# A change to a kernel

A Trainium2 kernel in raw Bass. Each change is traced through the code before it is run; then its result is given, and at the end why.

## The inputs

From the reference program:

~~~python
D_MODEL = 1024
BATCH = 1
SEQ = 256
DEPTH = 2
GRID_W = 64
N_Q_HEADS = 8
N_KV_HEADS = 2
HEAD_DIM = 64
Q_BLOCK = 128
ROPE_THETA = 10000.0
ATTN_WIDTH = N_Q_HEADS * HEAD_DIM
KV_WIDTH = N_KV_HEADS * HEAD_DIM
SGU_GROUPS = 8
SGU_WIDTH = 512
SGU_GROUP_DIM = SGU_WIDTH // SGU_GROUPS
SGU_CHUNK = 128
Q_END = ATTN_WIDTH
K_END = Q_END + KV_WIDTH
V_END = K_END + KV_WIDTH
Z_END = V_END + 2 * SGU_WIDTH
GA_END = Z_END + D_MODEL
IN_COLS = GA_END + D_MODEL
N_EXPERTS = 64
TOP_K = 8
N_GROUPS = 8
TOPK_GROUPS = 4
EXPERT_FF = 256
SHARED_FF = 256
ROUTED_SCALE = 2.5
MOE_BLOCK = 128
ALPHA = (2 * DEPTH) ** 0.25
BETA = (8 * DEPTH) ** -0.25
D_A = D_MODEL // 2
HEAD_A = 64
N_HEADS_A = D_A // HEAD_A
LORA_DECAY = 64
LORA_ICLR = 64
LORA_GATE = 128
N_DIR = 2
C_RWKV = 3 * D_A + N_DIR * LORA_DECAY + N_DIR * LORA_ICLR + LORA_GATE
RWKV_SPLITS = [D_A, 2 * D_A, 3 * D_A, 3 * D_A + N_DIR * LORA_DECAY,
               3 * D_A + N_DIR * LORA_DECAY + N_DIR * LORA_ICLR]
def setup_inputs(seed=0):
    out = dict(first_inputs(seed))
    for name, value in second_inputs(seed + 1).items():
        if name != "x":
            out[name + "_2"] = value
    return out
def setup_inputs(seed=0):
    import zlib
    import numpy as np
    out = dict(_drawn_inputs(seed))
    spreads = {}
    factors = {'q_scale': 8.0,
     'k_scale': 8.0,
     'sgu_ln_g': 7.632,
     'sgu_ln_b': 8.0,
     'b_spatial': 8.0,
     'norm_ffn1_2': 3.84,
     'k_k_2': 27.564,
     'ln_x_g_2': 24.168,
     'ln_x_b_2': 20.463,
     'q_gain_2': 5.321,
     'k_gain_2': 5.486,
     'subln_g_2': 14.353,
     'norm_ffn2_2': 5.274}
    for name, (base, spread) in spreads.items():
        noise = np.random.default_rng([zlib.crc32(name.encode()), seed]).standard_normal(out[name].shape)
        drawn = base * np.exp(spread * noise) if base else spread * noise
        out[name] = __import__('jax').numpy.asarray(drawn.astype(out[name].dtype))
    for name, factor in factors.items():
        out[name] = (out[name] * factor).astype(out[name].dtype)
    return out
~~~

## The kernel

This version passes the check below. Parts that the changes do not touch are left out, as marked.

~~~python
import math
from contextlib import ExitStack
import numpy as np
import concourse.bass as bass
from concourse import mybir
from concourse.alu_op_type import AluOpType as ALU
ACT = mybir.ActivationFunctionType
F32 = mybir.dt.float32
F32R = mybir.dt.float32r
AX = mybir.AxisListType.X
P = 128
D = 1024
S = 256
DT = D // P
MT = S // P
DEPTH = 2
BANK = 512
HD = 64
QH, KVH = 8, 2
QW, KVW = QH * HD, KVH * HD
QKW = QW + KVW
# ... lines 22 to 32 left out
MODS = ADA // P
ROWS = MODS + SG + DT
RW = 512
RT = RW // P
LORA = 64
CRW = 3 * RW + 4 * LORA + P
# ... lines 39 to 43 left out
CH = 64
# ... lines 45 to 55 left out
B_SLOTS, B_W = 4, 2048
NEG = -3.0e38
TAKEN = -3.3e38
def spread(ap, axis, n):
    a = ap.unsqueeze(axis)
    shape = list(a.shape)
    shape[axis] = n
    return a.broadcast_to(shape)
class Banks:
# ... lines 65 to 69 left out
    def take(self, key, bank):
        assert key not in self.uses, key
        self.uses[key] = (bank, self.count[bank])
        self.count[bank] += 1
    def claim(self, pe, key):
        b, n = self.uses[key]
        assert self.claims[b] == n, key
        self.claims[b] += 1
        if n:
            pe.wait_ge(self.freed[b], n)
        return self.t[b]
    def fill(self, ins, key):
        ins.then_inc(self.filled[self.uses[key][0]], 1)
    def read(self, eng, key):
        b, n = self.uses[key]
        eng.wait_ge(self.filled[b], n + 1)
        return self.t[b]
    def free(self, ins, key):
        ins.then_inc(self.freed[self.uses[key][0]], 1)
    def evacuated(self, eng, key):
        b, n = self.uses[key]
        eng.wait_ge(self.freed[b], n + 1)
# ... lines 92 to 101 left out
class Splits:
    def __init__(self, nc, ctx, prefix):
        self.nc, self.ctx, self.prefix, self.twins = nc, ctx, prefix, {}
    def buffer(self, name, shape):
        at = self.nc.sbuf_base
        plain = self.ctx.enter_context(self.nc.sbuf_tensor(self.prefix + name, shape, F32))
        self.twin(plain[:], name, at)
        return plain
    def part(self, name, arena, at, lo, n):
        view = arena[:, lo:lo + n]
        self.twin(view, name, at + 4 * lo)
        return view
    def twin(self, view, name, at):
        assert at % 32 == 0
        n = 1
        for w in view.shape[1:]:
            n *= w
# ... lines 119 to 126 stand in the diff
        return self(ap).bitcast(F32)
def first_block(nc, a, x_tok, consts):
    with ExitStack() as ctx:
        def sb(name, shape):
            return ctx.enter_context(nc.sbuf_tensor("f_" + name, shape, F32))
        parts_of = Splits(nc, ctx, "f_")
        def sem(name):
            return ctx.enter_context(nc.semaphore("f_" + name))
        def kept(name):
            return consts["kept_sem"]("f_" + name)
        ident, cosr, sinr, jlt = consts["ident"], consts["cos"], consts["sin"], consts["jlt"]
        assert nc.sbuf_base == consts["ring_at"]
        ringA = parts_of.buffer("ringA", [P, A_SLOTS, A_W])
        ringB = parts_of.buffer("ringB", [P, B_SLOTS, B_W])
        hT = parts_of.buffer("hT", [P, DT, S])
        ARENA = 16384
        arena_at = nc.sbuf_base
        arena = sb("arena", [P, ARENA])
# ... lines 145 to 148 left out
        hid = parts_of.buffer("hid", [P, 2, BANK])
        hid_high = parts_of.buffer("hid_high", [P, 2, BANK])
        rows = sb("rows", [DEPTH * ROWS, P])
        cols = sb("cols", [P, DEPTH * ROWS])
        mod = sb("mod", [P, MODS])
        modp1 = sb("modp1", [P, MODS])
# ... lines 155 to 163 left out
        def part(n):
            at[0] += n
            assert at[0] <= ARENA, at
            return arena[:, at[0] - n:at[0]]
        tmp = part(2560)
        p_tok = part(MT * TOKC).rearrange("p (m c) -> p m c", m=MT)
        gates = part(2 * DT * S).rearrange("p (t s) -> p t s", s=S)
        turned = part(2304)
        qT = part(4 * S).rearrange("p (t s) -> p t s", s=S)
        kT = part(KVH * S).rearrange("p (t s) -> p t s", s=S)
        wsT = part(SG * P).rearrange("p (g i) -> p g i", g=SG)
        oaT = part(4 * S).rearrange("p (t s) -> p t s", s=S)
# ... lines 176 to 181 left out
        u0, v0 = QKW + KVW, QKW + KVW + SGU
# ... lines 183 to 185 left out
        place_of = arena[:, 1152:1152 + MT * TURN_COLS].rearrange("p (m e) -> p m e", m=MT)
        code_of = parts_of.part("code_of", arena, arena_at, 1344, MT * TURN_COLS).rearrange("p (m e) -> p m e", m=MT)
        weight_of, nth = [router[:, n, :].rearrange("p (m e) -> p m e", m=MT) for n in (6, 8)]
        unused = arena[:, 1536:1537]
        rows_of = nc.alloc_sbuf_tensor_at("f_rows_of", [P, 2 * PAIRS], mybir.dt.int32, offset=arena_at + 4 * 2368)
        row_in, row_out = [rows_of[:, n * PAIRS:(n + 1) * PAIRS] for n in range(2)]
        silu_t = arena[:, 1600:1856]
        h_tok = arena[:, 1856:2112].rearrange("p (k q) -> p k q", k=2)
# ... lines 194 to 200 stand in the diff
        picked = arena[:, 12288:14336].rearrange("p (b k s) -> p b k s", b=2, k=DT)
        y_sum = arena[:, 14336:16384].rearrange("p (m c) -> p m c", m=MT)
        y_back = [ringA[:, 3, h * 2048:(h + 1) * 2048] for h in range(2)] + [ringB[:, j, :] for j in range(B_SLOTS)]
        ada_rows = hid_high[:, 0, :]
        y_weight = small[:, 208:208 + MT * TOPK]
# ... lines 206 to 211 left out
        sums = hid_high
        late_sums, late_part = [lnp[:, h, :].rearrange("p (b c) -> p b c", b=2) for h in range(2)]
        sgu_ln = silu_g
        s_go = kept("layer_cleared")
        left = kept("layer_left")
        names = ["a_slot0", "a_slot1", "a_slot2", "a_slot3", "b_slot0", "b_slot1", "b_slot2",
# ... lines 218 to 224 stand in the diff
        each = {n: sem(n) for n in names}
        nums = [s.num for s in each.values()]
        cleared = range(min(nums), max(nums) + 1)
        assert len(cleared) == len(nums) and s_go.num not in cleared
        params_landed, ln1_landed, ln2_landed = kept("params_landed"), kept("ln1_landed"), kept("ln2_landed")
# ... lines 230 to 237 left out
        std_ready, x_ready, codes_ready = each["std_ready"], each["x_ready"], each["codes_ready"]
        dve_steps, h_stored, h_rows_dve = each["dve_steps"], each["h_stored"], each["h_rows_dve"]
        mask_ready, places_ready, spilled = each["mask_ready"], each["places_ready"], each["spilled"]
        columns_ready, chosen_ready = each["columns_ready"], each["chosen_ready"]
        shared_hidden, shared_done, sel_ready = each["shared_hidden"], each["shared_done"], each["sel_ready"]
# ... lines 243 to 248 stand in the diff
        per_slot = 16 * PAIRS // 3
        spill_a, spill_b = [[kept(f"spill_{r}{j}") for j in range(4)] for r in "ab"]
        n_spilled = SPILL_COLS // 4
        arrived = each["arrived"]
        rows_landed = each["rows_landed"]
# ... lines 254 to 256 left out
        def plan(l):
            banks = Banks(psum, filled, freed)
            for b in range(4):
                banks.take(("xT", b), b)
            if l == 0:
                banks.take("cols", 5)
                banks.take(("ada rows", 0), 4)
                banks.take(("ada cols", 0), 5)
            gemm = [("q", 0), ("q", 1), ("kv", 0), ("kv", 1), ("u", 0), ("u", 1), ("v", 0), ("v", 1)]
            for n, key in enumerate(gemm):
                banks.take(key, n % 4)
            banks.take("rest ada", 1)
# ... lines 269 to 322 left out
            if l == 0:
                banks.take(("ada rows", 1), 2)
                banks.take(("ada cols", 1), 3)
# ... lines 326 to 329 left out
        def statics(slots, first, n):
            return sum(1 for t in range(n % slots, n + 1, slots) if t < first or not spills((t - first) // 2))
        def spill_pairs(b):
            return sum(1 for c in range(b) if spills(c))
        def columns(b):
            return E + 2 * spill_pairs(b) if spills(b) else 2 * (b - spill_pairs(b))
# ... lines 336 to 342 stand in the diff
        a_in = [stream.index(("in", c)) for c in range(n_in)]
        a_first, a_wa = third, len(stream)
        assert stream[a_first] == ("in", 0)
        a_wb, a_out, a_shared = a_wa + 1, a_wa + 2, a_wa + 4
        a_exp = a_shared + 1
        last_use = {a_in[c]: (name, 1) for c, name in enumerate(("q", "kv", "u", "v"))}
        last_use |= {a_in[4 + c]: ("gates", 2 * c + 1) for c in range(4)}
        last_use |= {a_wa: ("branch", DT - 1), a_wb: ("branch", DT - 1), a_out: ("out", 0, 1),
                     a_out + 1: ("out", 1, 1), a_shared: ("u", "shared")}
        def slotA(n):
            return ringA[:, n % A_SLOTS, :]
        def slotB(n):
            return ringB[:, n % B_SLOTS, :]
        def rows8(ap):
            return ap.rearrange("p (k c) -> p k c", k=DT)
# ... lines 358 to 362 left out
        def ada_place(l, c):
            return rows8(arena[:, 2560:2560 + A_W] if l and c == 3 else slotA(c))
        def a_count(n):
            return statics(A_SLOTS, a_exp, n) - (2 if n % A_SLOTS == a_first % A_SLOTS else 1)
        def a_filled(eng, n, l):
            if n == a_first:
# ... lines 369 to 374 stand in the diff
            eng.nop().then_inc(left, 1)
        def on_all(src):
            return src.unsqueeze(0).broadcast_to([P] + list(src.shape))
        def sync(sp):
            for l in range(DEPTH):
                banks = layer_banks[l]
                def slot_free(n):
# ... lines 382 to 384 left out
                    elif old >= third:
                        c = stream[old][1]
# ... lines 387 to 389 left out
                def load(n, dst, src):
                    slot_free(n)
                    half = dst.shape[1] // 2
                    for h in range(2):
                        sp.dma_start(dst[:, h * half:(h + 1) * half], src[:, h * half:(h + 1) * half]
                                     ).then_inc(a_landed[n % A_SLOTS], 16)
                def load_ada(n, c):
                    load(n, rows8(slotA(n)),
                         a["w_ada"][l, :, c * 512:(c + 1) * 512].rearrange("(k p) c -> p k c", p=P))
                def row(dst, src):
                    sp.dma_start(dst, src).then_inc(rows_landed, 16)
                def early_ada(l, c):
                    dst = ada_place(l, c)
                    src = a["w_ada"][l, :, c * 512:(c + 1) * 512].rearrange("(k p) c -> p k c", p=P)
                    for h in range(2):
                        sp.dma_start(dst[:, h * 4:(h + 1) * 4], src[:, h * 4:(h + 1) * 4]).then_inc(ada_landed[c], 16)
# ... lines 406 to 414 left out
                def first_columns(l, n):
                    dst = rows8(slotA(n))[:, :, 0:QW]
                    src = a["w_in"][l, :, 0:QW].rearrange("(k p) c -> p k c", p=P)
                    for h in range(2):
                        sp.dma_start(dst[:, h * 4:(h + 1) * 4], src[:, h * 4:(h + 1) * 4]).then_inc(in_ahead, 16)
                if l == 0:
                    slot_free(a_first)
                    first_columns(0, a_first)
                for n, (kind, c) in enumerate(stream):
                    if n <= a_first:
                        continue
                    if kind == "ada":
                        load_ada(n, c)
                    else:
                        w = edges[c + 1] - edges[c]
                        load(n, rows8(slotA(n))[:, :, 0:w],
# ... lines 431 to 498 left out
                sp.wait_ge(y_room, 1)
# ... lines 500 to 511 left out
        def gpsimd(pool):
            for l in range(DEPTH):
                banks = layer_banks[l]
                def param(dst, src):
                    pool.dma_start(dst, src).then_inc(params_landed, 16)
# ... lines 517 to 544 left out
                def fetch(dst, name, turn, landed):
                    i = turn - E
                    pool.indirect_dma_start(
                        out=dst, out_offset=None, in_=a[name].rearrange("l e (p k) c -> (l e p) (k c)", p=P),
                        in_offset=bass.IndirectOffsetOnAxis(ap=chosen[:, i:i + 1], axis=0),
                        bounds_check=DEPTH * E * P - 1, oob_is_err=False).then_inc(landed, 16)
# ... lines 551 to 568 left out
                pool.wait_ge(chosen_ready, 1)
# ... lines 570 to 590 left out
        def tensor(pe):
            mm = nc.tensor.matmul
            turn = nc.tensor.transpose
            def landed(n):
                a_filled(pe, n, l)
# ... lines 596 to 635 left out
            def find_rows(b):
                ps = banks.claim(pe, ("row", b))
                pe.wait_ge(sel_ready, b + 1)
# ... lines 639 to 693 left out
            pe.wait_ge(consts["landed"], consts["count"])
            pe.wait_ge(consts["x_landed"], 32)
            for l in range(DEPTH):
# ... lines 697 to 701 left out
                to_features("xT", x_tok, 4)
                def ada_columns(c):
                    if c == 2 * third:
                        banks.claim(pe, "rest ada")
                    ps = banks.t[banks.uses["rest ada"][0]]
# ... lines 707 to 712 left out
                    if c == n_ada - 1:
                        banks.fill(last, "rest ada")
                    else:
                        last.then_inc(late_used if late else early_used, 1)
                def gate_columns(g):
                    w = rows8(slotA(a_in[4 + g // 2]))
                    if g % 2 == 0:
                        landed(a_in[4 + g // 2])
                    ps = banks.claim(pe, ("gates", g))
                    o = 2 * (g % 2) * P
                    banks.fill(hidden(ps, w[:, :, o:o + 2 * P]), ("gates", g))
# ... lines 724 to 740 stand in the diff
                    if g == 1:
                        ada_columns(8)
                ada_columns(4)
                pe.wait_ge(params_landed, l * n_params + n_params)
                for g in range(2):
# ... lines 746 to 770 left out
                for h in range(QH + 1):
# ... lines 772 to 782 left out
                    if h:
# ... lines 784 to 792 left out
                        if g % 2:
                            key = ("oT", g // 2)
                            ps = banks.claim(pe, key)
                            for t in range(MT):
                                for r in (g - 1, g):
                                    o, kv = (r % 2) * HD, QKW + (r // (QH // KVH)) * HD
# ... lines 799 to 851 left out
                pe.wait_ge(mask_ready, 1)
# ... lines 853 to 865 left out
                pe.wait_ge(places_ready, 1)
# ... lines 867 to 871 left out
                pe.wait_ge(spilled, 1)
# ... lines 873 to 884 left out
                pe.wait_ge(shared_hidden, 1)
                shared_down(0)
                banks.evacuated(pe, "turned")
                pe.wait_ge(columns_ready, 1)
# ... lines 889 to 917 left out
        def scalar(act):
            f = nc.scalar.activation
            def roots(n, width):
                act.wait_ge(var_ready, n)
                f(small[:, 32:32 + width], small[:, 0:width], ACT.Sqrt).then_inc(std_ready, 1)
            def modulate(name, bank, shift, scale):
                ps = banks.read(act, (name, bank))
                for t in range(2):
                    j = 2 * bank + t
                    last = f(hT[:, j, :], ps[:, t * S:(t + 1) * S], ACT.Identity,
                             bias=mod[:, shift + j:shift + j + 1], scale=modp1[:, scale + j:scale + j + 1])
# ... lines 929 to 934 stand in the diff
                         lambda ps: ps[:, :].rearrange("p (k s) -> p k s", k=4))
            for l in range(DEPTH):
                banks = layer_banks[l]
                if l == 0:
                    take("cols", cols[:, :], lambda ps: ps[:, 0:DEPTH * ROWS])
# ... lines 940 to 950 stand in the diff
                for name, c0 in (("u", u0), ("v", v0)):
                    for m in range(MT):
                        take((name, m), p_tok[:, m, c0:c0 + SGU], lambda ps: ps[:, :], ACT.Gelu)
                roots(2, MT)
                def take_gates(g):
# ... lines 956 to 959 left out
                for g in range(3):
                    dst = kT if g == 2 else qT[:, 2 * g:2 * g + 2, :]
                    take(("qkT", g), dst, lambda ps: ps[:, :].rearrange("p (t s) -> p t s", t=2))
                for h in range(QH + 1):
                    if 1 <= h <= 4:
                        take_gates(3 + h)
                    if h < QH:
# ... lines 967 to 970 left out
                        for m in range(MT):
                            last = f(prob[:, h % 2, m, :], ps[:, m * S:(m + 1) * S], ACT.Exp,
                                     bias=small[:, 104 + 2 * (h % 2) + m:105 + 2 * (h % 2) + m],
                                     scale=HD ** -0.5,
# ... lines 975 to 987 left out
                for b in range(2):
                    modulate("x2T", b, 3 * DT, 4 * DT)
                for m in range(MT):
                    ps = banks.read(act, ("x_tok", 2 * m))
                    banks.free(f(h_rows[:, m, :, 0:64].rearrange("p k s -> p s k"),
                                 ps[:, :].rearrange("p (s k) -> p s k", k=DT), ACT.Copy), ("x_tok", 2 * m))
# ... lines 994 to 1006 left out
                        ps = banks.read(act, ("up", b))
                        f(silu_t, ps[:, 0:FF], ACT.Silu).then_inc(silu_ready, 1)
                    if b + 2 < PAIRS:
                        take_picked(b + 2)
# ... lines 1011 to 1016 stand in the diff
            tt, ts, red = v.tensor_tensor, v.tensor_scalar, v.tensor_reduce
            dve.wait_ge(consts["landed"], consts["count"])
            dve.wait_ge(consts["x_landed"], 32)
            v.memset(one[:, :], 1.0)
            for l in range(DEPTH):
                banks = layer_banks[l]
                step = Chain(dve, dve_steps)
                def modulate(name, bank, shift, scale):
                    ps = banks.read(dve, (name, bank))
                    for t in range(2):
                        j = 2 * bank + t
                        last = ts(hT[:, j, :], ps[:, t * S:(t + 1) * S], modp1[:, scale + j:scale + j + 1],
                                  mod[:, shift + j:shift + j + 1], ALU.mult, ALU.add)
                    banks.free(last, (name, bank))
                def select(b):
# ... lines 1032 to 1034 left out
                    out = parts_of(sel[:, b % 3, :, :]).rearrange("p m (j s) -> p m j s", j=2)
                    tt(out, spread(spread(iota_cap, 1, 2), 1, MT), spread(place_of[:, :, c:c + 2], 3, CAP),
                       ALU.is_equal).then_inc(sel_ready, 1)
                def take_rows(b):
                    ps = banks.read(dve, ("row", b))
                    halves = [(slice(j * CAP, (j + 1) * CAP), slice(j, j + 1)) for j in range(2)]
                    for o, j in halves:
                        last = ts(unused[o, :], ps[o, j], 0.0, no_row[o, :], ALU.is_equal, ALU.mult)
# ... lines 1043 to 1047 left out
                    ts(row_in[:, b:b + 1], row_out[:, b:b + 1], 3, None, ALU.logical_shift_right).then_inc(row_ready, 1)
# ... lines 1049 to 1060 left out
                def norm_x(n, landed, done, src):
# ... lines 1062 to 1068 left out
                    ts(small[:, 0:MT], mv[:, :, 1], 1e-5, None, ALU.add).then_inc(var_ready, 1)
                    dve.wait_ge(std_ready, n)
                    step(v.reciprocal(small[:, 64:64 + MT], small[:, 32:32 + MT]))
                    for m in range(MT):
                        last = ts(x_tok[:, m, :], src[:, m, :], mv[:, m, 0:1], small[:, 64 + m:65 + m],
                                  ALU.subtract, ALU.mult)
                    step(last)
                    dve.wait_ge(landed, l * 32 + 32)
# ... lines 1077 to 1084 left out
                def sum_chunk(c):
                    n = a_ada[c]
                    a_filled(dve, n, l)
                    sums_free(dve, c)
                    w, out = rows8(slotA(n)), sums[:, c % 2, :]
                    last = ts(out, w[:, 0, :], cond[:, 0:1], None, ALU.mult)
# ... lines 1091 to 1094 left out
                def take_early(l):
                    ps = banks.read(dve, ("ada cols", l))
                    found = ps[:, :].rearrange("p (j c r) -> p j c r", j=4, c=4)[:, :, :, 0]
                    n = 4 * third
                    banks.free(tt(mod[:, 0:n].rearrange("p (c j) -> p j c", j=4), found,
                                  cols[:, ROWS * l:ROWS * l + n].rearrange("p (c j) -> p j c", j=4), ALU.add),
                               ("ada cols", l))
                    banks.evacuated(dve, ("ada cols", l))
                    ts(modp1[:, 0:n], mod[:, 0:n], 1.0, None, ALU.add).then_inc(early_mod, 1)
                    dve.wait_ge(early_mod, l + 1)
                def take_mod():
                    c0, c1 = 4 * third, MODS
                    ps = banks.read(dve, "rest ada")
                    banks.free(tt(mod[:, c0:c1], ps[:, 0:c1 - c0], cols[:, ROWS * l + c0:ROWS * l + c1], ALU.add), "rest ada")
                    banks.evacuated(dve, "rest ada")
                    ts(modp1[:, c0:c1], mod[:, c0:c1], 1.0, None, ALU.add).then_inc(mod_ready, 1)
                    dve.wait_ge(mod_ready, 1)
# ... lines 1112 to 1118 stand in the diff
                dve.wait_ge(params_landed, l * n_params + n_params)
                qn = tmp[:, 0:MT * QKW].rearrange("p (m c) -> p m c", m=MT)
                for m in range(MT):
                    last = tt(qn[:, m, :], p_tok[:, m, 0:QKW], p_tok[:, m, 0:QKW], ALU.mult)
                step(last)
                step(red(small[:, 64:64 + MT * NH], tmp[:, 0:MT * QKW].rearrange("p (h d) -> p h d", d=HD),
                         AX, ALU.add))
                ts(small[:, 0:MT * NH], small[:, 64:64 + MT * NH], 1.0 / HD, 1e-6, ALU.mult, ALU.add
# ... lines 1127 to 1141 left out
                for m in range(MT):
                    even, odd = qh[:, m, :, 0::2], qh[:, m, :, 1::2]
                    c, s = spread(cosr[:, m, :], 1, NH), spread(sinr[:, m, :], 1, NH)
                    for n, (x, y) in enumerate(((even, c), (odd, s), (even, s), (odd, c))):
# ... lines 1146 to 1148 left out
                    tt(out[:, :, 0::2], parts[0], parts[1], ALU.subtract)
# ... lines 1150 to 1164 left out
                ts(small[:, 0:MT], mv[:, :, 1], 1e-5, None, ALU.add).then_inc(var_ready, 1)
                dve.wait_ge(std_ready, 2)
                step(v.reciprocal(small[:, 64:64 + MT], small[:, 32:32 + MT]))
                for m in range(MT):
                    last = ts(v_ln[:, m, :], p_tok[:, m, v0:v0 + SGU], mv[:, m, 0:1], small[:, 64 + m:65 + m],
                              ALU.subtract, ALU.mult)
# ... lines 1171 to 1272 left out
                dve.nop().then_inc(mask_ready, 1)
# ... lines 1274 to 1284 left out
                dve.nop().then_inc(places_ready, 1)
# ... lines 1286 to 1294 left out
                dve.nop().then_inc(spilled, 1)
# ... lines 1296 to 1300 left out
                dve.nop().then_inc(shared_hidden, 1)
# ... lines 1302 to 1304 left out
                banks.free(v.tensor_copy(spill[:, 3:4], ps[0:E, 0:1]), "before")
# ... lines 1306 to 1309 left out
                v.scalar_tensor_tensor(counts, since, 1.0, one_of, ALU.add, ALU.mult).then_inc(columns_ready, 1)
# ... lines 1311 to 1316 left out
                dve.nop().then_inc(chosen_ready, 1)
# ... lines 1318 to 1375 left out
                dve.nop().then_inc(y_room, 1)
# ... lines 1377 to 1390 left out
def second_block(nc, a, x_tok, consts):
    with ExitStack() as ctx:
        def sb(name, shape):
            return ctx.enter_context(nc.sbuf_tensor("s_" + name, shape, F32))
        parts_of = Splits(nc, ctx, "s_")
        def sem(name):
            return ctx.enter_context(nc.semaphore("s_" + name))
# ... lines 1398 to 1410 left out
        hT = parts_of.buffer("hT", [P, DT, S])
        ARENA = 29072
        arena_at = nc.sbuf_base
        arena = sb("arena", [P, ARENA])
# ... lines 1415 to 1435 left out
        def view(lo, n, dims=None, **kw):
# ... lines 1437 to 1439 left out
        ringB = parts_of.part("ringB", arena, arena_at, 0, B_SLOTS * B_W).rearrange("p (b c) -> p b c", b=B_SLOTS)
# ... lines 1441 to 1445 left out
        hid_high = parts_of.part("hid_high", arena, arena_at, 24576, 1024).rearrange("p (b c) -> p b c", b=2)
        hT_high = parts_of.part("hT_high", arena, arena_at, 25600, 2048).rearrange("p (t s) -> p t s", s=S)
        hT_low = parts_of.part("hT_low", arena, arena_at, 20480, 2048).rearrange("p (t s) -> p t s", s=S)
# ... lines 1449 to 1503 left out
        each = {n: sem(n) for n in names}
# ... lines 1505 to 1508 left out
        assert sorted(n for part in cleared for n in part) == runs
# ... lines 1510 to 1617 left out
        a_in = a_at + 3
# ... lines 1619 to 1629 left out
        def slotA(n):
            return ringA[:, slot_of[n], :]
        def a_filled(eng, n, l):
            if n < slots_A:
                eng.wait_ge(consts["up_ahead"][n], 32 * l + 32)
            else:
                eng.wait_ge(a_landed[slot_of[n]], 32 * (slot_of[:n + 1].count(slot_of[n]) - 1))
        def rows8(ap):
            return ap.rearrange("p (k c) -> p k c", k=DT)
        def slotB(n):
            return ringB[:, n % B_SLOTS, :].rearrange("p (k c) -> p k c", k=2)
        MIX = 7
        def mix_chunk(c):
            width = 512 if c < MIX - 1 else CRW - 1536
# ... lines 1644 to 1650 left out
        def sync(sp):
            for l in range(DEPTH):
# ... lines 1653 to 1686 left out
                def row(dst, src):
                    sp.dma_start(dst, src).then_inc(rows_landed, 16)
# ... lines 1689 to 1711 left out
                for c in range(2):
                    dst = rows8(w_out[c])
# ... lines 1714 to 1730 left out
                for part in cleared:
                    sp.sem_clear(part)
                sp.nop().then_inc(s_go, 1)
        n_params = 16 * 10
        def gpsimd(pool):
            for dst, name in ((masks[:, :, :], "masks"), (dist[:, :, :], "dist"), (heads1[:, :], "heads"),
                              (headsel[:, :, :], "headsel")):
                pool.dma_start(dst, a["const_" + name]).then_inc(tables_landed, 16)
            for l in range(DEPTH):
                banks = layer_banks[l]
                def param(dst, src):
                    pool.dma_start(dst, src).then_inc(params_landed, 16)
# ... lines 1743 to 1755 left out
        def tensor(pe):
            mm = nc.tensor.matmul
            turn = nc.tensor.transpose
            def landed(n):
                a_filled(pe, n, l)
# ... lines 1761 to 1839 left out
            for l in range(DEPTH):
# ... lines 1841 to 1848 left out
                for c in range(3):
                    pe.wait_ge(mix_low, c + 1)
                    w, high = mix_chunk(c)
# ... lines 1852 to 1860 left out
                for g in range(8):
                    if g % 2 == 0:
                        pe.wait_ge(mix_low, 3 + g // 2 + 1)
                    w, high = mix_chunk(3 + g // 2)
# ... lines 1865 to 2098 left out
        def scalar(act):
            f = nc.scalar.activation
            root_count = [0]
            def roots(width):
                root_count[0] += 1
                act.wait_ge(var_ready, root_count[0])
                f(small[:, 32:32 + width], small[:, 0:width], ACT.Sqrt).then_inc(std_ready, 1)
# ... lines 2106 to 2109 left out
            def split_up(k, s):
# ... lines 2111 to 2114 left out
                f(parts_of(highA[:, s % 2, :]), slotA(n), ACT.Copy).then_inc(highA_ready, 1)
            def split_down(k, s):
# ... lines 2117 to 2120 left out
                f(parts_of(highB[:, s % 2, :]), ringB[:, s % B_SLOTS, :], ACT.Copy).then_inc(highB_ready, 1)
            def mix_up(c):
                a_filled(act, a_at + c, l)
                banks.read(act, ("u", 0, STEPS - 2 + c) if c < 2 else ("at", c - 2, 1) if c < 5 else ("rw", 2 * (c - 5) + 1))
                w, high = mix_chunk(c)
                f(parts_of(high), w, ACT.Copy).then_inc(mix_high, 1)
            def norm(k, at):
# ... lines 2128 to 2140 left out
                for b in range(2):
                    key = ("xT", k, b)
                    ps = banks.read(act, key)
                    for t in range(2):
                        j = 2 * b + t
                        f(hT[:, j, :], ps[:, t * S:(t + 1) * S], ACT.Copy, scale=cols[:, at + j:at + j + 1])
                        last = f(parts_of(hT_high[:, j, :]), ps[:, t * S:(t + 1) * S], ACT.Copy,
                                 scale=cols[:, at + j:at + j + 1])
# ... lines 2149 to 2157 left out
            for l in range(DEPTH):
# ... lines 2159 to 2171 left out
                dst = [rkv[:, t, :] for t in range(12)] + [low[:, t, :] for t in range(3)]
# ... lines 2173 to 2210 left out
                for d in range(2):
# ... lines 2212 to 2214 left out
                    for name, at, out in (("dec", r_w0, sw), ("rate", r_a0, ic)):
                        for g in range(2):
                            ps = banks.read(act, (name, d, g))
                            for t in range(2):
                                j = 2 * g + t
                                last = f(out[:, j * S:(j + 1) * S], ps[:, t * S:(t + 1) * S], ACT.Sigmoid,
                                         bias=cols[:, at + d * RT + j:at + d * RT + j + 1])
# ... lines 2222 to 2225 left out
                    f(Bt, cs.rearrange("p (t s) -> p t s", s=S), ACT.Exp, scale=DECAY).then_inc(exps_ready, 1)
# ... lines 2227 to 2258 left out
        def vector(dve):
            v = nc.vector
            tt, ts, red, stt = v.tensor_tensor, v.tensor_scalar, v.tensor_reduce, v.scalar_tensor_tensor
# ... lines 2262 to 2266 left out
            for l in range(DEPTH):
# ... lines 2268 to 2274 left out
                def variance(out, in_, scale, eps):
                    ts(out, in_, scale, eps, ALU.mult, ALU.add).then_inc(var_ready, 1)
                def norm(k, at):
# ... lines 2278 to 2297 left out
                    for b in range(4):
                        banks.evacuated(dve, ("xT", k, b))
                        two = slice(2 * b, 2 * b + 2)
                        tt(parts_of((hT_low if k == 1 else hT)[:, two, :]), hT[:, two, :], parts_of.value(hT_high[:, two, :]),
                           ALU.subtract).then_inc(mix_split if k == 1 else hT_split, 1)
                    if k == 1:
                        mix_down(1)
                def split_up(k, s):
                    w = slotA(ffn_first[k] + s)
                    dve.wait_ge(highA_ready, (k // 2) * STEPS + s + 1)
                    tt(parts_of(w), w, parts_of.value(highA[:, s % 2, :]), ALU.subtract).then_inc(lowA_ready, 1)
                def mix_down(c):
                    w, high = mix_chunk(c)
                    dve.wait_ge(mix_high, c + 1)
                    tt(parts_of(w), w, parts_of.value(high), ALU.subtract).then_inc(mix_low, 1)
                def split_down(k, s):
                    w = ringB[:, s % B_SLOTS, :]
                    dve.wait_ge(highB_ready, (k // 2) * STEPS + s + 1)
                    tt(parts_of(w), w, parts_of.value(highB[:, s % 2, :]), ALU.subtract).then_inc(lowB_ready, 1)
# ... lines 2317 to 2377 left out
                dst = [rkv[:, t, :] for t in range(12)] + [low[:, t, :] for t in range(3)]
# ... lines 2379 to 2392 left out
                for s in range(2 * BH + 2):
                    if s < 2 * BH:
# ... lines 2395 to 2402 left out
                        ts(small[:, o:o + 2], small[:, 88:90], -HD ** -0.5, None, ALU.mult).then_inc(max_ready, 1)
# ... lines 2404 to 2446 left out
                for d in range(2):
# ... lines 2448 to 2460 left out
                    tt(ce, cs, sw, ALU.subtract).then_inc(cum_ready, 1)
# ... lines 2462 to 2524 left out
                    for n, c in enumerate(scan_order[d]):
                        o, m = (c % 2) * CH, c // 2
                        part = slice(o, o + CH)
                        if n == 0:
                            v.tensor_copy(SA[part, m, :], SA0[part, m, :]).then_inc(sa_ready, 1)
# ... lines 2530 to 2612 left out
def program(nc, a, out):
    with ExitStack() as ctx:
        def sb(name, shape):
            return ctx.enter_context(nc.sbuf_tensor(name, shape, F32))
        x_tok = sb("x_tok", [P, MT, D])
        consts = {
# ... lines 2619 to 2623 left out
            "landed": ctx.enter_context(nc.semaphore("constants_landed")),
            "x_landed": ctx.enter_context(nc.semaphore("x_landed")),
            "count": 5 * 16,
            "kept_sem": lambda name: ctx.enter_context(nc.semaphore(name)),
            "up_ahead": [ctx.enter_context(nc.semaphore(f"up_ahead{s}")) for s in range(3)],
# ... lines 2629 to 2637 left out
        with nc.Block() as block:
            @block.sync
            def _(sp):
                for m in range(MT):
                    sp.dma_start(x_tok[:, m, :], x_v[:, m, :]).then_inc(consts["x_landed"], 16)
                for name in ("ident", "cos", "sin", "jlt", "moe"):
                    sp.dma_start(consts[name][:, :, :] if name in ("cos", "sin") else consts[name][:, :],
                                 a["const_" + name]).then_inc(consts["landed"], 16)
# ... lines 2646 to 2725 left out
~~~

## The check

Each version is built for the chip and then run in the instruction-level simulator with its race detector on. The run must end, and the outputs must be finite and agree with the reference within bounds. A version can fail by a data race, a semaphore race, a deadlock, NaN or inf, wrong values, a read of memory that it has not written, or a refusal by the build. The simulator fills memory that was never written with NaN and refuses most reads of bytes that still belong to an earlier tile.

## Change 1, to the kernel above

~~~diff
--- before.py
+++ after.py
@@ -119,8 +119,9 @@
         twin = self.nc.alloc_sbuf_tensor_at(f"{self.prefix}{name}_parts", [P, n], F32R, offset=at)
         self.twins.setdefault(view.name, []).append((view.offset, n, twin))
     def __call__(self, ap):
+        last = ap.offset + sum((n - 1) * stride for stride, n in list(ap.ap)[1:])
         for lo, n, twin in self.twins[ap.name]:
-            if lo <= ap.offset < lo + n:
+            if lo <= ap.offset and last < lo + n:
                 return bass.AP(twin, ap.offset - lo, [(n, P)] + list(ap.ap)[1:])
         raise KeyError(ap.name)
     def value(self, ap):
@@ -194,7 +195,12 @@
         hidT = arena[:, 2112:2368].rearrange("p (k s) -> p k s", k=2)
         h_rows = arena[:, 2560:4608].rearrange("p (m k q) -> p m k q", m=MT, k=DT)
         fetched = arena[:, 4608:7680].rearrange("p (b k q) -> p b k q", b=3, k=DT)
-        sel = parts_of.part("sel", arena, arena_at, 7680, 768).rearrange("p (b m s) -> p b m s", b=3, m=MT)
+        sel = hid_high[:, :, :].rearrange("p a b -> p (a b)")[:, 0:768].rearrange("p (b m s) -> p b m s", b=3, m=MT)
+        high_q = parts_of.part("high_q", arena, arena_at, 6144, 4096).rearrange("p (k c) -> p k c", k=DT)
+        high_kv = parts_of.part("high_kv", arena, arena_at, 12544, 2048).rearrange("p (k c) -> p k c", k=DT)
+        high_u = ringB[:, 2:4, :].rearrange("p a (k c) -> p (a k) c", k=4)
+        in_highs = [high_q, high_kv, high_u, high_q]
+        hT_high, hT_low = [ringB[:, n, :].rearrange("p (k s) -> p k s", k=DT) for n in range(2)]
         y_tok = arena[:, 8448:11520].rearrange("p (b n c) -> p b n c", b=3, n=2)
         pwT = arena[0:E, 11520:11520 + 2 * S]
         spill = arena[0:E, 12032:12032 + 4 + 3 * SPILL_COLS]
@@ -218,7 +224,7 @@
                  "b_slot3", "early_summed", "late_summed", "early_used", "late_used", "pool_steps", "ada_used", "mod_ready",
                  "rotated", "vln_ready", "gated_ready", "max_ready", "prob_ready", "merged", "var_ready",
                  "std_ready", "x_ready", "codes_ready", "dve_steps", "rows_landed", "h_stored", "h_rows_dve",
-                 "mask_ready", "places_ready", "spilled", "columns_ready", "chosen_ready", "shared_hidden", "shared_done", "sel_ready",
+                 "mask_ready", "h_low", "in_high", "in_low", "places_ready", "spilled", "columns_ready", "chosen_ready", "shared_hidden", "shared_done", "sel_ready",
                  "silu_ready", "row_ready", "y_room", "y_gated", "y_summed", "arrived"]
         names += [f"y_back{i}" for i in range(MT * TOPK // 2)]
         names += [f"bank_filled{i}" for i in range(8)] + [f"bank_freed{i}" for i in range(8)]
@@ -243,6 +249,8 @@
         silu_ready, row_ready = each["silu_ready"], each["row_ready"]
         y_room, y_gated, y_summed = each["y_room"], each["y_gated"], each["y_summed"]
         ada_used, cond_ready, early_mod = each["ada_used"], kept("cond_ready"), kept("early_mod")
+        first_high = kept("first_high")
+        h_low, in_high, in_low = each["h_low"], each["in_high"], each["in_low"]
         ada_landed, in_ahead = [kept(f"ada{c}") for c in range(4)], kept("in_ahead")
         y_landed = [each[f"y_back{i}"] for i in range(MT * TOPK // 2)]
         fetch_landed, y_stored = [[kept(f"{r}{j}") for j in range(3)] for r in ("fetched", "y_stored")]
@@ -336,7 +344,7 @@
         n_ada, n_in = ADA // 512, 8
         third = n_ada // 3
         stream = [("ada", c) for c in range(third)]
-        stream += [("in", 0), ("ada", 8), ("in", 1), ("in", 2), ("ada", 9), ("in", 3), ("in", 4), ("ada", 4),
+        stream += [("in", 0), ("ada", 8), ("in", 1), ("in", 2), ("in", 3), ("ada", 9), ("in", 4), ("ada", 4),
                    ("in", 5), ("ada", 5), ("ada", 10), ("in", 6), ("ada", 6), ("in", 7), ("ada", 7), ("ada", 11)]
         assert len(stream) == n_ada + n_in and third == 4
         a_ada = [stream.index(("ada", c)) for c in range(n_ada)]
@@ -369,6 +377,8 @@
                 eng.wait_ge(in_ahead, 32 * l + 32)
             else:
                 eng.wait_ge(a_landed[n % A_SLOTS], 32 * a_count(n))
+        def in_chunk(c):
+            return rows8(slotA(a_in[c]))[:, :, 0:2 * KVW if c == 1 else 512]
         def leave(eng, l):
             eng.nop().then_inc(arrived, 1)
             eng.wait_ge(s_go, l + 1)
@@ -724,17 +734,36 @@
                 if l == 0:
                     pe.wait_ge(cond_ready, 1)
                     early_ada(0)
+                pe.wait_ge(first_high, l + 1)
                 for b in range(4):
                     banks.evacuated(pe, ("xT", b))
-                for c, name in enumerate(("q", "kv", "u", "v")):
-                    width = 2 * KVW if name == "kv" else 512
-                    w = rows8(slotA(a_in[c]))
-                    landed(a_in[c])
-                    for m in range(MT):
+                wide = [(m, m * P, (m + 1) * P) for m in range(MT)]
+                ps_of = [banks.claim(pe, ("q", m)) for m in range(MT)]
+                for m, lo, hi in wide:
+                    for k in range(DT):
+                        mm(ps_of[m][:, :], parts_of(hT_high[:, k, lo:hi]), parts_of(high_q[:, k, :]),
+                           start=(k == 0), stop=False)
+                pe.wait_ge(h_low, 4)
+                for m, lo, hi in wide:
+                    for k in range(DT):
+                        mm(ps_of[m][:, :], parts_of(hT_low[:, k, lo:hi]), parts_of(high_q[:, k, :]),
+                           start=False, stop=False)
+                pe.wait_ge(in_low, 1)
+                for m, lo, hi in wide:
+                    for k in range(DT):
+                        last = mm(ps_of[m][:, :], parts_of(hT_high[:, k, lo:hi]), parts_of(in_chunk(0)[:, k, :]),
+                                  start=False, stop=(k == DT - 1))
+                    banks.fill(last, ("q", m))
+                for c, name in ((1, "kv"), (2, "u"), (3, "v")):
+                    w, high = in_chunk(c), in_highs[c]
+                    width = w.shape[2]
+                    pe.wait_ge(in_low, c + 1)
+                    for m, lo, hi in wide:
                         ps = banks.claim(pe, (name, m))
                         for k in range(DT):
-                            last = mm(ps[:, 0:width], hT[:, k, m * P:(m + 1) * P], w[:, k, 0:width],
-                                      start=(k == 0), stop=(k == DT - 1))
+                            for x, (hx, wx) in enumerate(((hT_high, high), (hT_low, high), (hT_high, w))):
+                                last = mm(ps[:, 0:width], parts_of(hx[:, k, lo:hi]), parts_of(wx[:, k, :]),
+                                          start=(k == 0 and x == 0), stop=(k == DT - 1 and x == 2))
                         banks.fill(last, (name, m))
                 for g in range(4):
                     gate_columns(g)
@@ -929,6 +958,22 @@
                 banks.free(last, (name, bank))
             def take(key, dst, view, func=ACT.Copy):
                 banks.free(f(dst, view(banks.read(act, key)), func), key)
+            def mod_in(bank):
+                ps = banks.read(act, ("xT", bank))
+                for t in range(2):
+                    j = 2 * bank + t
+                    for dst in (hT[:, j, :], parts_of(hT_high[:, j, :])):
+                        last = f(dst, ps[:, t * S:(t + 1) * S], ACT.Identity,
+                                 bias=mod[:, j:j + 1], scale=modp1[:, DT + j:DT + j + 1])
+                banks.free(last, ("xT", bank))
+            def first_up(l):
+                a_filled(act, a_first, l)
+                f(parts_of(high_q), in_chunk(0), ACT.Copy).then_inc(first_high, 1)
+            def in_up(c):
+                a_filled(act, a_in[c], l)
+                if c == 3:
+                    banks.read(act, ("q", 1))
+                f(parts_of(in_highs[c]), in_chunk(c), ACT.Copy).then_inc(in_high, 1)
             def take_picked(b):
                 for h in range(2):
                     take(("pick", b, h), picked[:, b % 2, 4 * h:4 * h + 4, :],
@@ -940,11 +985,15 @@
                     banks.evacuated(act, "cols")
                     f(cond[:, :], cols[:, MODS + SG:ROWS], ACT.Silu).then_inc(cond_ready, 1)
                     take(("ada rows", 0), ada_rows, lambda ps: ps[:, :])
+                    first_up(0)
                 act.wait_ge(early_mod, l + 1)
                 for b in range(2):
-                    modulate("xT", b, 0, DT)
+                    mod_in(b)
+                for c in (1, 2):
+                    in_up(c)
                 for m in range(MT):
                     take(("q", m), p_tok[:, m, 0:QW], lambda ps: ps[:, :])
+                in_up(3)
                 for m in range(MT):
                     take(("kv", m), p_tok[:, m, QW:u0], lambda ps: ps[:, 0:2 * KVW])
                 roots(1, MT * 10)
@@ -1011,6 +1060,8 @@
                 roots(4, MT)
                 if l + 1 < DEPTH:
                     take(("ada rows", l + 1), ada_rows, lambda ps: ps[:, :])
+                    act.wait_ge(y_room, 1)
+                    first_up(l + 1)
                 leave(act, l)
         def vector(dve):
             v = nc.vector
@@ -1112,7 +1163,23 @@
                 if l == 0:
                     take_early(0)
                 for b in range(2, 4):
-                    modulate("xT", b, 0, DT)
+                    ps = banks.read(dve, ("xT", b))
+                    for t in range(2):
+                        j = 2 * b + t
+                        for dst in (hT[:, j, :], parts_of(hT_high[:, j, :])):
+                            last = ts(dst, ps[:, t * S:(t + 1) * S], modp1[:, DT + j:DT + j + 1],
+                                      mod[:, j:j + 1], ALU.mult, ALU.add)
+                    banks.free(last, ("xT", b))
+                for b in range(4):
+                    banks.evacuated(dve, ("xT", b))
+                    two = slice(2 * b, 2 * b + 2)
+                    tt(parts_of(hT_low[:, two, :]), hT[:, two, :], parts_of.value(hT_high[:, two, :]), ALU.subtract
+                       ).then_inc(h_low, 1)
+                dve.wait_ge(first_high, l + 1)
+                for c in range(4):
+                    if c:
+                        dve.wait_ge(in_high, c)
+                    tt(parts_of(in_chunk(c)), in_chunk(c), parts_of.value(in_highs[c]), ALU.subtract).then_inc(in_low, 1)
                 NH = QH + KVH
                 for key in (("q", 0), ("q", 1), ("kv", 0), ("kv", 1)):
                     banks.evacuated(dve, key)
~~~

### Trace

1. Hunks in order.
- `Splits.__call__`: a twin must now contain both the first and the last element of the view.
- `sel` moves from arena 7680..8448 into columns 0..768 of `hid_high`. New twins are `high_q` (arena 6144..10240) and `high_kv` (12544..14592). `hT_high` and `hT_low` are ringB slots 0 and 1, and `high_u` is slots 2 and 3.
- Semaphores: `h_low`, `in_high`, `in_low` are cleared per layer, and `first_high` is kept.
- Stream: `("in", 3)` and `("ada", 9)` swap, giving n=8 and n=9.
- PE: the q/kv/u/v GEMMs become three F32R products.
- ACT: `mod_in`, `first_up` and `in_up` are new, with `first_up(l + 1)` at the layer end.
- DVE: high writes, h_low subtraction and four in-place weight subtractions are new.

2. Is every `parts_of` view inside one twin? `high_q[:, k, :]` spans 512 of 4096 columns, and `high_kv` is 8 x 256 = 2048, exactly its twin. `ringB[:, 2:4, :]` split with k=4 has a step of 512 and an outer step of 2048 = 4 x 512, so `(a k)` merges to eight rows of 512. The ringA, ringB and hid_high twins cover whole buffers. `sel` ends at 768 of 1024. Pairs in `ap.ap` are (step, count), as the loop unpacks them. No `KeyError` follows.

3. What shares the arena bytes? The counter rises from 0: `tmp` 0..2560, `p_tok` 2560..6144 (1792 per token block), `gates` 6144..10240. Thus `high_q` is exactly `gates`, and `high_kv` covers `qT`, `kT` and the first 512 columns of `wsT`.
- Does taking q m=1 touch `high_kv`? It writes 4352..4864, which ends before `high_kv` starts.
- kv m=1 writes 4864..5120 only after `("kv", 1)` is filled, and by then PE has finished with `high_kv`. DVE's read preceded `in_low` 2, which PE awaited.
- `tmp` is next written by the qn products, after DVE waits for the kv evacuations.
- `gates` is written from gate banks that PE fills after v, the last reader of `high_q`.

4. `high_q` is reused for c=3. `in_up(3)` does `banks.read(act, ("q", 1))`. That fill follows the low-weight pass, which needed `in_low` 1, DVE's read of `high_q`. All three q products are earlier on PE, whose matmuls the Trainium skill (TensorE page) says complete in program order. The overwrite is ordered.

5. Stream and slots, with four A slots: in0 n=4 slot 0, ada8 n=5 slot 1, in1 n=6 slot 2, in2 n=7 slot 3, in3 n=8 slot 0, ada9 n=9 slot 1. The load of n=8 waits for the use of n=4, `("q", 1)`. DVE now blocks at `in_high` 3 before its later ada sums; does in3 then need an ada8 sum? At n=8 it does not; it would have at n=9. The wait value for n=8 counts t=0,4,8, less 2, giving 1: correct, because ada0 and the first in chunk land on other semaphores. For n=9: t=1,5,9, less 1, giving 2. Later, n=12 waits for v and n=13 for ada9. The relative ada order is unchanged.

6. Progress at layer 0. ACT takes the ada rows, then `first_up(0)` (in_ahead 32), `mod_in(0..1)`, in_up(1), in_up(2), take q, in_up(3). PE runs `early_ada(0)` before `first_high` 1, so no cycle with ada rows shows. DVE raises `h_low` to 4 and `in_low` to 1 without q output. PE then fills q1, sync loads in3, ACT raises `in_high` to 3, DVE raises `in_low` to 4. The u banks 0 and 1 await the q evacuations, which ACT does before `in_up(3)`. No cycle.

7. PSUM groups. q0 and q1 are open together in banks 0 and 1, so one start does not clear the other's bits. Each has start at k=0 of the first pass and stop at the last k of the third. kv/u/v start at k=0, x=0 and stop at k=7, x=2. Claims keep the `plan` order per bank. F32R operands stand on both sides of each matmul, and all were written through `parts_of`; both producers write SBUF.

8. Readiness of hT parts. `banks.free(last, ("xT", bank))` sits on the last of four in-order writes. PE waits for all four evacuations before `hT_high`, and for `h_low` 4 before `hT_low`. DVE waits for each evacuation before subtracting ACT's halves, and reads its own only after that wait. hT itself stays full fp32 for the gates.

9. Layer end: `first_up(1)` writes 6144..10240. Old occupants are `fetched` (to 7680), `y_tok` (8448 on) and the layer-1 ada chunk 3, placed at 2560..6656. That chunk overlaps 6144..6656. Is it still being read? `take(("ada rows", l + 1))` precedes, and its bank holds the results of all four early chunks by the `c=4` view in `take_early`; the fill line is left out. `roots(4, MT)` follows DVE's sum of returned y rows, so the `y_tok` stores are over. ACT also waits `y_room`. It needs `in_ahead` 64 before `leave`; sync issues `first_columns` in its own layer only when l == 0, so the layer-1 issue belongs to layer 0. Its exact place is left out. An issue after the clear would hang here, but no printed line puts it there.

10. ringB as scratch. Previous y_back reads in ringB end before `leave`. The first B loads of a layer are left out. If they follow the in/ada loop in sync, n=19 waits for the use of n=15, well after v, so scratch is dead. `high_u` is written by `in_up(2)` and last read by u1.

11. `sel` in `hid_high`. `sums` also lives there, read by PE for ada chunks 4 to 7. `take_mod` waits for `rest ada`, filled at chunk 11, before the second modulation and hence before routing selects. `ada_rows` for layer 1 overwrites columns 0..512 at the layer end, before `roots(4, MT)` in neither engine's view but shown after it in ACT order, when selection products are consumed. Other users of `hid_high` are left out.

12. Accuracy: high x high, low x high and high x low are summed; only low x low is dropped. The new semaphores start at zero each layer except `first_high`, awaited as l + 1. SBUF allocation does not grow.

13. Weighing: printed lines close the slot cycle, the PSUM groups and the overlap with gates. The riskiest new access is ACT's `high_q` write at the end of layer 0, closed by the ada-rows take, `roots(4, MT)` and the `y_room` wait. The residual risk is in unseen ringB loads and the unseen `in_ahead` issue. The forecast is a pass.

Verdict before the run: it passes the check (chance of passing: 73 in 100).

### Result

The version passed the check. It also gave the right result on a Trainium2 chip.

## Why change 1 passed

A near version read memory that it had not written, or went out of bounds:

~~~text
RuntimeError: Attempt to read data for sbuf tensor f_sel_parts_57 (id: 42) accessed memory that's potentially conflicting with
  - f_high_v_parts_60 (line 119, 
~~~

From that version to this one:

~~~diff
--- before.py
+++ after.py
@@ -196,10 +196,9 @@
         h_rows = arena[:, 2560:4608].rearrange("p (m k q) -> p m k q", m=MT, k=DT)
         fetched = arena[:, 4608:7680].rearrange("p (b k q) -> p b k q", b=3, k=DT)
-        sel = parts_of.part("sel", arena, arena_at, 7680, 768).rearrange("p (b m s) -> p b m s", b=3, m=MT)
-        high_q = parts_of.part("high_q", arena, arena_at, 8448, 4096).rearrange("p (k c) -> p k c", k=DT)
+        sel = hid_high[:, :, :].rearrange("p a b -> p (a b)")[:, 0:768].rearrange("p (b m s) -> p b m s", b=3, m=MT)
+        high_q = parts_of.part("high_q", arena, arena_at, 6144, 4096).rearrange("p (k c) -> p k c", k=DT)
         high_kv = parts_of.part("high_kv", arena, arena_at, 12544, 2048).rearrange("p (k c) -> p k c", k=DT)
         high_u = ringB[:, 2:4, :].rearrange("p a (k c) -> p (a k) c", k=4)
-        high_v = parts_of.part("high_v", arena, arena_at, 6144, 4096).rearrange("p (k c) -> p k c", k=DT)
-        in_highs = [high_q, high_kv, high_u, high_v]
+        in_highs = [high_q, high_kv, high_u, high_q]
         hT_high, hT_low = [ringB[:, n, :].rearrange("p (k s) -> p k s", k=DT) for n in range(2)]
         y_tok = arena[:, 8448:11520].rearrange("p (b n c) -> p b n c", b=3, n=2)
~~~

The easiest place to break is name lookup, not time. `__call__` returns the first twin in `self.twins[ap.name]` that contains the view, and the twins of one arena share one list.

The near version listed `sel` (7680 to 8448) before `high_v` (6144 to 10240). The whole-view write in `in_up` starts at 6144 and resolves to `high_v`. The product reads one row at a time with `parts_of(wx[:, k, :])`. Row k=3 starts at 6144 + 3 x 512 = 7680 and ends at 8191, so it lies inside `sel`, and the new `last < lo + n` test does not reject it. The PE operand was therefore named `f_sel_parts` over bytes written as `f_high_v_parts`, the two names in the message. The reading instruction is not printed, so that it is this matmul is likely.

Here `sel` is a view of `hid_high`, and `in_highs` uses `high_q` again. The printed first-block arena parts other than `code_of` are 6144 to 10240 and 12544 to 14592. They are disjoint, so each row of `high_q` finds its writer's twin.

The second use of `high_q` is ordered by `banks.read(act, ("q", 1))`: that fill follows every q matmul, and PE awaited `in_low` 1 first. The lookup rule comes from the code, the refusal from the message.

The trace in hindsight. The forecast was right. Steps 3 and 4 decided it, by showing that `high_q` fits over `gates` and that its reuse for c=3 is ordered. Step 2 is incomplete: it asked whether each view lies inside a twin, not whether an earlier twin in the list also contains it, which is how the near version failed; disjoint parts close that here.

Steps 9, 10 and 11 rested on left-out lines: the layer-1 `in_ahead` issue, the first ringB loads and the other users of `hid_high`. The simulator run settles those doubts for the simulator; the chip's right result is a separate report.

To carry over. When a change adds alias views looked up by offset in one buffer, check every sliced row, not only the whole view, against all registered ranges in list order, so that the read resolves to the name that wrote the bytes.
